# A change to a kernel

A Trainium2 kernel in Tile. Each change is traced through the code before it is run; then its result is given, and at the end why.

## The inputs

From the reference program:

~~~python
D_MODEL = 1024
BATCH = 1
SEQ = 1024
DEPTH = 1
GRID_W = 64
EPS = 1e-6
ATTN_HEADS = 8
ATTN_KV_HEADS = 2
ATTN_HEAD_DIM = 64
ATTN_WIDTH = ATTN_HEADS * ATTN_HEAD_DIM
KV_WIDTH = ATTN_KV_HEADS * ATTN_HEAD_DIM
Q_BLOCK = 128
ROPE_THETA = 10000.0
MLSTM_HEADS = 4
MLSTM_HEAD_DIM = 128
MLSTM_WIDTH = MLSTM_HEADS * MLSTM_HEAD_DIM
MLSTM_CHUNK = 64
CONV_WIDTH = 5
N_GATES = 4 * MLSTM_HEADS
FORGET_BIAS_LO = 3.0
FORGET_BIAS_HI = 6.0
MIX_WIDTH = ATTN_WIDTH + MLSTM_WIDTH
IN_PROJ_WIDTH = ATTN_WIDTH + 2 * KV_WIDTH + 4 * MLSTM_WIDTH + N_GATES
FFN_HIDDEN = 256 * ((8 * D_MODEL + 3 * 256 - 1) // (3 * 256))
HEAD_DIM = 64
MIX_WIDTH_2 = D_MODEL
FOX_HEADS = (MIX_WIDTH_2 // 2) // HEAD_DIM
SWA_Q_HEADS = (MIX_WIDTH_2 // 2) // HEAD_DIM
SWA_KV_HEADS = 2
SWA_GROUP = SWA_Q_HEADS // SWA_KV_HEADS
WINDOW = 128
RMS_EPS = 1e-6
FOX_W = FOX_HEADS * HEAD_DIM
SWA_W = SWA_Q_HEADS * HEAD_DIM
SWA_KV_W = SWA_KV_HEADS * HEAD_DIM
_drawn_inputs = setup_inputs
def setup_inputs(seed=0):
    out = dict(first_inputs(seed))
    for name, value in second_inputs(seed + 1).items():
        if name != "x":
            out[name + "_2"] = value
    return out
def setup_inputs(seed=0):
    import zlib
    import numpy as np
    out = dict(_drawn_inputs(seed))
    spreads = {}
    factors = {'norm_mix_g': 8.0,
     'q_norm_g': 8.0,
     'k_norm_g': 8.0,
     'conv_b': 200.0,
     'mlstm_norm_g': 33.208,
     'norm_ffn_g': 3.961,
     'final_norm_g': 8.108,
     'sinks_2': 64.0,
     'b_ada_2': 5.733,
     'g_pre_2': 3.399,
     'g_post_2': 13.622}
    for name, (base, spread) in spreads.items():
        noise = np.random.default_rng([zlib.crc32(name.encode()), seed]).standard_normal(out[name].shape)
        drawn = base * np.exp(spread * noise) if base else spread * noise
        out[name] = jnp.asarray(drawn.astype(out[name].dtype))
    for name, factor in factors.items():
        out[name] = (out[name] * factor).astype(out[name].dtype)
    return out
~~~

## The kernel

This version passes the check below. Parts that the changes do not touch are left out, as marked.

~~~python
import math
from contextlib import ExitStack
import numpy as np
import concourse.bass as bass
import concourse.tile as tile
from concourse import mybir
F32 = mybir.dt.float32
F32R = mybir.dt.float32r
BF16 = mybir.dt.bfloat16
I32 = mybir.dt.int32
AF = mybir.ActivationFunctionType
ALU = mybir.AluOpType
# ... lines 13 to 15 left out
P = 128
D = 1024
S = 1024
NT = S // P
NK = D // P
# ... lines 21 to 29 left out
SX = 'B'
NPT = 6
FOXBANKS = dict(A=2, B=2, C=1, O=1)
FOXBANKS2 = dict(A=2, B=3, O=1)
PROGRAM = ("z4 z5 q0 z0 L0 S00 S01 S02 S03 S04 S05 S06 S07 F00 F01 F02 F03 z6 z7 q1 z1 L1 S10 S11 S12 S13 S14 S15 S16 S17 "
           "F10 F11 F12 F13 q2 z2 L2 q3 z3 B F20 F21 F22 F23 L3 F30 F31 F32 F33")
YORDER = (4, 5, 0, 1, 6, 7, 2, 3)
class Kernel:
    def __init__(self, tc, ins, out):
        self.tc, self.nc, self.i, self.out = tc, tc.nc, ins, out
    def dbg(self, name, ap):
        if name in DIAG:
            self.nc.sync.dma_start(DIAG[name], ap)
    def pool(self, name, bufs=1, space=None, side=None):
        kw = {"name": name, "bufs": bufs}
        if space is not None:
            kw["space"] = space
        else:
            kw["side"] = side or "right"
            kw["reuse_waits"] = "tile"
        return self.tc.tile_pool(**kw)
    def store(self, dst, src):
        getattr(self.nc, STQ).dma_start(dst, src)
    def raw(self):
        return self.wp.tile([P, 1056], F32, name="wr", tag="wr", bufs=2)
# ... lines 55 to 63 left out
            hi, lo = (self.w2.tile([P, 1056], F32R, name=x, tag=x, bufs=4) for x in ("vh", "vl"))
# ... lines 65 to 76 left out
    def mm3(self, ps, l, r, first, last):
        mm = self.nc.tensor.matmul
        mm(ps, l[0], r[0], start=first, stop=False)
        mm(ps, l[0], r[1], start=False, stop=False)
        mm(ps, l[1], r[0], start=False, stop=last)
    def banks(self, **n):
        self.pst.close()
        self.pn = n
        self.pp = self.pst.enter_context(self.tc.tile_pool(name="ps_" + "".join(n), bufs=1, space=PSUM, reuse_waits="tile"))
    def ps(self, tag):
        return self.pp.tile([P, 1024 if tag == "A" else 512], F32, name="ps" + tag, tag=tag, bufs=self.pn[tag])
    def psA(self):
        return self.ps("A")
    def psB(self):
        return self.ps("B")
    def psC(self):
        return self.ps("C")
    def rstd(self, pool, ss, n, scale, tag):
        nc = self.nc
        t = pool.tile([P, n], F32, name=f"rs_{tag}", tag=f"rs_{tag}", bufs=2)
        nc.gpsimd.tensor_scalar(t, ss, scale, EPS, op0=ALU.mult, op1=ALU.add)
        nc.gpsimd.tensor_tensor(t, t, self.mhalf[:, 0:1].to_broadcast([P, n]), op=ALU.pow)
        return t
    def run(self):
        nc, tc = self.nc, self.tc
        with ExitStack() as st:
            e = st.enter_context
            self.cp = e(self.pool("const", side="left"))
            self.wp = e(self.pool("w", side="left"))
            self.left = e(ExitStack())
            self.right = e(ExitStack())
# ... lines 108 to 114 stand in the diff
            self.block2()
    def constants(self):
        nc, cp = self.nc, self.cp
        c = lambda n, name, dt=F32: cp.tile([P, n], dt, name=name)
        self.ident = c(P, "ident")
        nc.gpsimd.memset(self.ident, 0.0)
        nc.gpsimd.affine_select(out=self.ident, in_=self.ident, pattern=[[-1, P]], compare_op=ALU.not_equal,
                                fill=1.0, base=0, channel_multiplier=1)
        self.identr = c(P, "identr", F32R)
# ... lines 124 to 144 left out
    def cond(self, name):
        nc = self.nc
        t = self.cp.tile([P, NK], F32, name="cond_" + name)
# ... lines 148 to 150 left out
    def mod_sum(self, pool, cond, src, c0, n, tags, acc_tag):
        nc = self.nc
        acc = pool.tile([P, n], F32, name="acc", tag=acc_tag[0], bufs=acc_tag[1])
        for k in range(NK):
            tag, bufs = tags[k % len(tags)]
            w = pool.tile([P, n], F32, name="wa", tag=tag, bufs=bufs)
            nc.sync.dma_start(w, src[k * P:(k + 1) * P, c0:c0 + n])
            if k == 0:
                nc.vector.tensor_scalar(acc, w, cond[:, 0:1], None, op0=ALU.mult)
            else:
                nc.vector.scalar_tensor_tensor(acc, w, cond[:, k:k + 1], acc, op0=ALU.mult, op1=ALU.add)
        return acc
    def mod_col(self, pool, cond, src, j, bias, n=512, tags=(("wa", 4),), acc_tag=("acc", 2)):
        nc = self.nc
        col = self.cp.tile([P, NK], F32, name=f"mod{j}_{src.tensor.name}")
        m = n // P
        for h in range(D // n):
            acc = self.mod_sum(pool, cond, src, j * D + h * n, n, tags, acc_tag)
            ps = self.ps(self.mt)
            for k in range(m):
                nc.tensor.matmul(ps[:, k:k + 1], acc[:, k * P:(k + 1) * P], self.ones[:, 0:1], start=True, stop=True)
            nc.vector.tensor_add(col[:, m * h:m * h + m], ps[:, :m], bias[:, j * NK + m * h:j * NK + m * h + m])
        return col
    def mod_row(self, pool, cond, src, j, bias_src, n=512, tags=(("wa", 4),), acc_tag=("acc", 2), row_pool=None, row_tag="mb"):
        nc = self.nc
        d = self.dp.tile([1, D], F32, name=f"drow{j}_{src.tensor.name}")
        for h in range(D // n):
            acc = self.mod_sum(pool, cond, src, j * D + h * n, n, tags, acc_tag)
            for q in range(0, n, 512):
                c = slice(h * n + q, h * n + q + 512)
                ps = self.ps(self.mt)
                nc.tensor.matmul(ps[0:1, :], self.ones[:, 0:1], acc[:, q:q + 512], start=True, stop=True)
                b = (row_pool or pool).tile([1, D], F32, name="mb", tag=row_tag, bufs=1)[:, :512]
                nc.sync.dma_start(b, bias_src[0:1, j * D + c.start:j * D + c.stop])
                nc.vector.tensor_add(b, ps[0:1, :], b)
                self.store(d[:, c], b)
        return d
    def gcol(self, name, sc):
        nc = self.nc
        t = self.cp.tile([P, NK], F32, name="G_" + name)
        nc.sync.dma_start(t, self.i[name])
        nc.vector.scalar_tensor_tensor(t, sc, 1.0, t, op0=ALU.add, op1=ALU.mult)
        return t
    def h_tiles(self, ks=range(NK), halves=range(2)):
        mk = lambda n: self.hp.tile([P, 512], F32R, name=n, tag="h", bufs=self.hbufs)
        return {(x, k): (mk(f"hh{x}{k}"), mk(f"hl{x}{k}")) for x in halves for k in ks}
    def sumsq(self, pool, x, scale=1.0):
        nc = self.nc
        junk = pool.tile([P, D], F32, name="junk", tag="junk", bufs=1)
        ss = pool.tile([P, 1], F32, name="ss", tag="ss", bufs=2)
        nc.scalar.activation(junk, x, AF.Square, accum_out=ss)
        return ss
# ... lines 203 to 209 stand in the diff
            nc.scalar.activation(f, ps, AF.Identity, scale=G[:, k:k + 1], bias=sh[:, k:k + 1])
            hi, lo = hT[t4, k]
            nc.vector.tensor_copy(hi, f)
            nc.vector.tensor_sub(lo, f, hi.bitcast(F32))
    def proj_tok(self, hT, groups, t):
        c = slice(t % 4 * P, (t % 4 + 1) * P)
        for k in range(NK):
            l = [x[:, c] for x in hT[t // 4, k]]
            mm = self.nc.tensor.matmul
# ... lines 219 to 221 left out
            for ps, r in groups:
                mm(ps, l[1], r[k][0], start=False, stop=(k == NK - 1))
    def proj_T(self, hT, page, half, ps, width=P):
        for k in range(NK):
            s = slice(k * width, (k + 1) * width)
            self.mm3(ps, (page[0][:, s], page[1][:, s]), hT[half, k], k == 0, k == NK - 1)
    def pages_tok(self, src, per, width, wide=True):
        r = []
        for p in range(src.shape[0]):
            hi, lo = self.page(src[p], per * width, wide=wide if wide is not None else p >= 2)
            for q in range(per):
                s = slice(q * width, (q + 1) * width)
                r.append((hi[:, s], lo[:, s]))
        return r
    def block1(self):
# ... lines 237 to 241 left out
        hT = self.h_tiles()
        with self.pool("p0") as p0:
            xs = [p0.tile([P, D], F32, name="x0", tag="x0", bufs=4) for t in range(NT)]
            def norm(t):
                x = xs[t]
                nc.sync.dma_start(x, i["x"][t * P:(t + 1) * P, :])
                ss = self.sumsq(p0, x)
                r = self.rstd(p0, ss, 1, 1.0 / D, "n")
                nc.vector.tensor_scalar(x, x, r[:, 0:1], None, op0=ALU.mult)
            sc1 = self.mod_col(p0, cond, i["w_ada"], 1, bada, tags=(("wa", 12),))
            for t in range(4):
                norm(t)
            sh1 = self.mod_col(p0, cond, i["w_ada"], 0, bada, tags=(("wa", 12),))
            G1 = self.gcol("norm_mix_g", sc1)
            self.to_hT(p0, xs[:4], 0, G1, sh1, hT)
            for t in range(4, 8):
                norm(t)
            self.to_hT(p0, xs[4:], 1, G1, sh1, hT)
        self.dbg("hT0", hT[0, 0][0].bitcast(F32))
        self.banks(X=2, B=2, C=2, F=2)
        for n in "XXBBCCFF":
            self.ps(n)
        self.mt = self.st = "F"
        with self.pool("mem") as self.pe, self.pool("mem2") as p:
            for n, b in (("W", 3), ("st", 1), ("yq1", 1), ("yk1", 1), ("yq0", 1), ("yk0", 1)):
                self.pe.tile([P, D], F32, name=n, tag=n, bufs=b)
# ... lines 268 to 275 left out
            kw = {"n": D, "tags": (("Mb", 3), ("hsum", 2)), "acc_tag": ("og", 3)}
            g1_d = self.mod_row(p, cond, i["w_ada"], 2, i["b_ada"], row_pool=self.pe, row_tag="st", **kw)
            sc2 = self.mod_col(p, cond, i["w_ada"], 4, bada, **kw)
            sh2 = self.mod_col(p, cond, i["w_ada"], 3, bada, **kw)
            g2_d = self.mod_row(p, cond, i["w_ada"], 5, i["b_ada"], row_pool=self.pe, row_tag="st", **kw)
# ... lines 281 to 283 left out
            for h in range(5):
# ... lines 285 to 294 left out
                if h in (2, 3):
                    for n in "qk":
                        self.pe.tile([P, D], F32, name="done", tag=f"y{n}{h % 2}", bufs=1)
                if prev:
                    ym_d.append(self.mem_end(p, prev, og[h - 1]))
                prev = cur
        with self.pool("a1p") as p:
            for n, w in (("stk", 1024), ("xn8", 512), ("yr8", 512), ("yr28", 512), ("sq8", 512)):
                p.tile([P, w], F32, name=n, tag=n, bufs=1 if n == "sq8" else 2)
            q_d, k_d, v1_d = self.qkv1(p, hT)
        self.left.close()
        self.hp, self.hbufs = self.left.enter_context(self.pool("h2", side="left")), 32
        self.banks(A=2, B=3, O=1)
# ... lines 308 to 317 stand in the diff
        v_d = self.dp.tile([4, P, NT, P], F32, name="v_d")
        gb = p.tile([P, NT, 16], F32, name="gb")
        gbias = p.tile([P, 16], F32, name="gbias")
        nc.sync.dma_start(gbias, i["gate_b"].to_broadcast([P, 16]))
        w = self.pages_tok(i["w_vg"], 2, 528)
        for t in range(NT):
            for half in range(2):
                ps = self.psC()
                c = slice(half * 264, (half + 1) * 264)
# ... lines 327 to 331 left out
                self.store(v_d[2 * half:2 * half + 2, :, t, :].rearrange("h p d -> p h d"), v)
        return v_d, gb
    def proj_ogate(self, p, hT, ng, h):
        nc = self.nc
        page = self.page(self.i["w_o"][h], 1024)
        og = p.tile([P, S], F32, name="og", tag="og", bufs=3)
        for half in range(2):
# ... lines 339 to 343 left out
    def conv_pair(self, p, hT, cw, h):
        nc = self.nc
        r = []
        for n in (2 * h, 2 * h + 1):
            page = self.page(self.i["w_qk"][n], 1024)
            xp = self.pe.tile([P, S + 64], F32, name="xp", tag="xp", bufs=1)[:, :S + 4]
            nc.vector.memset(xp[:, 0:2], 0.0)
            nc.vector.memset(xp[:, S + 2:], 0.0)
# ... lines 352 to 355 left out
            y = self.pe.tile([P, S], F32, name="y", tag="y" + "qk"[n % 2] + str(h % 2), bufs=1)
            nc.scalar.activation(y, xp[:, 0:S], AF.Identity, scale=cw[:, n, 0:1], bias=cw[:, n, 5:6])
            for j in range(1, 5):
                nc.vector.scalar_tensor_tensor(y, xp[:, j:j + S], cw[:, n, j:j + 1], y, op0=ALU.mult, op1=ALU.add)
            t = xp[:, 0:S]
            nc.scalar.activation(t, y, AF.Tanh)
            nc.vector.scalar_tensor_tensor(y, t, 1.0, y, op0=ALU.add, op1=ALU.mult)
            self.dbg(f"conv{n}", y[:, :512])
            r.append(y)
# ... lines 365 to 384 left out
    def mem_gates(self, p, gb):
# ... lines 386 to 393 left out
        ps = self.psB()
# ... lines 395 to 401 left out
        for d in range(2):
# ... lines 403 to 406 left out
            step = self.w2.tile([4, 1056], F32, name="step", tag="vh", bufs=4)[:, :S]
            nc.gpsimd.memset(step, 0.0)
            sv = step.rearrange("p (c t) -> p c t", t=P)
            X = self.w2.tile([4, 1056], F32, name="X", tag="vl", bufs=4)
            M = X[:, 0:S]
            Mv = M.rearrange("p (c t) -> p c t", t=P)
            mc, mL = X[:, S:S + 8], X[:, S + 8:S + 16]
            src, dst = (slice(0, NT - 1), slice(1, NT)) if d == 0 else (slice(1, NT), slice(0, NT - 1))
            nc.vector.tensor_copy(sv[:, dst, 0 if d == 0 else P - 1], gp[0:4, src])
            for half in range(2):
                ps = self.psB()
# ... lines 418 to 421 left out
            r, q = (M, step) if d == 0 else (M[:, ::-1], step[:, ::-1])
# ... lines 423 to 426 left out
            self.store(md[d], X[:, :1040])
            Xs.append(M)
        Mcol = self.psB()
# ... lines 430 to 436 left out
        for d in range(2):
            for h in range(4):
                nc.sync.dma_start(mm[:, d, h, :], md[d][h:h + 1, S:S + 16].to_broadcast([P, 16]))
# ... lines 440 to 447 left out
        for n, v in (("b", b), ("acol", a), ("fl", fl), ("ws", ws)):
            self.dbg("g_" + n, v)
        return {"a": a, "fl": fl, "ws": ws, "mm": mm, "dec": dec, "md": md}
    def mem_start(self, p, h, qk, v_d, g):
# ... lines 452 to 458 left out
        for half in range(2):
            ps = self.psB()
# ... lines 461 to 464 left out
        kw = [self.w2.tile([P, 1056], F32, name="kw", tag="vh", bufs=4)[:, :S].rearrange("p (c t) -> p c t", t=P) for d in range(2)]
        for half in range(2):
            ps = self.psB()
            for c in range(4):
                nc.tensor.transpose(ps[:, c * P:(c + 1) * P], k3[:, half * 4 + c, :], self.ident)
            for d in range(2):
                for c in range(4):
                    cc = half * 4 + c
                    nc.scalar.activation(kw[d][:, cc, :], ps[:, c * P:(c + 1) * P], AF.Copy, scale=col[d]("ws")[:, cc:cc + 1])
        return {"h": h, "q3": q3, "v1": v1, "col": col, "st": st, "kw": kw, "W": {}, "qw": {}, "C": {}}
    def mem_prep(self, p, m, d, g):
        nc = self.nc
        h, v1, col, kw = m["h"], m["v1"], m["col"], m["kw"]
        Mb = p.tile([P, NT, P], F32, name="Mb", tag="Mb", bufs=3)
        getattr(nc, MBQ).dma_start(Mb, g["md"][d][h:h + 1, 0:S].rearrange("o (c t) -> o c t", t=P).to_broadcast([P, NT, P]))
# ... lines 480 to 490 left out
        for n in range(0, NT - 1, 3):
            ps = self.ps(SX)
            cs = order[n:min(n + 3, NT - 1)]
            for x, c in enumerate(cs):
                nc.tensor.matmul(ps[:, x * 129:(x + 1) * 129], kw[d][:, c, :], v1[:, c, :], start=True, stop=True)
# ... lines 496 to 535 left out
    def mem_end(self, p, m, og):
        nc = self.nc
        h, hsum = m["h"], m["hsum"]
        self.dbg(f"hsum{h}", hsum)
# ... lines 540 to 543 left out
        r = self.rstd(p, ss, NT, 1.0 / P, "m")
        nc.vector.tensor_tensor(hsum, hsum, r.unsqueeze(2).to_broadcast([P, NT, P]), op=ALU.mult)
        ym = self.dp.tile([2, P, S], F32, name=f"ym_d{h}")
        hi = hsum.rearrange("p c t -> p (c t)")
        for half in range(2):
# ... lines 549 to 554 left out
        self.store(ym[0], hi)
        self.store(ym[1], og)
        self.dbg(f"ymem{h}", hi)
        return ym
    def rope_tile(self, p, ps, n, tab, r, half):
# ... lines 560 to 569 left out
        nc.vector.tensor_tensor(v3(y), v3(xn), tab[:, 0:1, :].to_broadcast([P, n, 64]), op=ALU.mult)
        y2 = p.tile([P, w], F32, name=f"yr2{n}", bufs=2 if n == 8 else 1)
        na = 32 // half
        for a in range(na):
            sw = lambda ap: ap[:, :w].rearrange("p (h a b c) -> p h a b c", a=na, b=2, c=half)[:, :, a]
            tb = tab[:, 1:2, a * 2 * half:(a + 1) * 2 * half].rearrange("p o (b c) -> p o b c", c=half)
# ... lines 576 to 578 left out
    def q_stack(self, p, y, q_d, t, scale=1.0):
# ... lines 580 to 583 left out
        for half in range(2):
# ... lines 585 to 590 left out
            self.store(q_d[half * 4:half * 4 + 4, :, t * P:(t + 1) * P].rearrange("h p t -> p h t"), o)
    def k_stack(self, p, y, k_d, t):
# ... lines 593 to 602 left out
        self.store(k_d[:, :, t * P:(t + 1) * P].rearrange("h p t -> p h t"), o)
    def qkv1(self, p, hT):
        nc, i, dp = self.nc, self.i, self.dp
        q_d = dp.tile([8, P, S], F32, name="q_d")
        k_d = dp.tile([4, P, S], F32, name="k_d")
        v_d = dp.tile([P, NT, 256], F32, name="v1_d")
        if True:
# ... lines 610 to 616 left out
            for which in (1, 0):
                w = self.pages_tok(i["w_q"], 2, 512, None) if which == 0 else self.pages_tok(i["w_kv"], 4, 256, False)
                nh = 8 if which == 0 else 2
                n = nh * 64
                for t in range(NT):
                    ps = self.psC()
                    self.proj_tok(hT, [(ps if which == 0 else ps[:, :256], w)], t)
# ... lines 624 to 627 left out
                    r = self.rstd(p, ss[:, :nh], nh, 1.0 / 64, f"a{which}")
                    tab = p.tile([P, 2, 64], F32, name="tab", bufs=2)
                    nc.sync.dma_start(tab, i["rope1"][t])
                    nc.gpsimd.tensor_tensor(tab, tab, gk if which else gq, op=ALU.mult)
                    y = self.rope_tile(p, ps, nh, tab, r, 16)
                    if which == 0:
                        self.q_stack(p, y, q_d, t)
                    else:
# ... lines 636 to 638 left out
                        self.store(v_d[:, t, :], v.rearrange("p j d -> p (j d)").bitcast(F32))
        return q_d, k_d, v_d
    def attn1(self, p, q_d, k_d, v_d, ym_d):
        nc = self.nc
        V = p.tile([P, NT, 2, P], F32R, name="V1")
        nc.gpsimd.dma_start(V.rearrange("p t j d -> p t (j d)"), v_d.bitcast(F32R))
        yT = {}
        for hp in range(4):
# ... lines 647 to 653 left out
            yT.update(y)
            for qp in range(4):
                O = []
                for x in range(2):
# ... lines 658 to 668 left out
                    O.append(self.pv(pt, NT, NT, lambda kt: V[:, kt, j, :]))
# ... lines 670 to 673 left out
            self.dbg(f"yT{hp}", y[0, hp][0][:, :256].bitcast(F32))
        for h in range(4):
            y = self.h_tiles(ks=[4 + h])
            yT.update(y)
            for half in range(2):
                for x in range(2):
                    nc.gpsimd.dma_start(y[half, 4 + h][x], ym_d[h][x][:, half * 512:(half + 1) * 512].bitcast(F32R))
        return yT
    def rope2_tables(self, p):
        nc, i = self.nc, self.i
        pi_ = p.tile([P, NT], I32, name="pos_i")
        nc.sync.dma_start(pi_, i["positions_2"])
        pos = p.tile([P, NT], F32, name="pos")
# ... lines 687 to 696 stand in the diff
            u = 2.0 ** (math.floor(math.log2(rest)) - 6)
            parts.append(math.floor(rest / u) * u)
            rest -= parts[-1]
        parts.append(rest)
        big = 12582912.0
        for w in range(2):
            nc.vector.tensor_scalar(kk, ang, 1 / two_pi, 0.0 if w == 0 else 0.25, op0=ALU.mult, op1=ALU.add)
            nc.vector.tensor_scalar(kk, kk, big, big, op0=ALU.add, op1=ALU.subtract)
            for n, c in enumerate(parts):
                nc.vector.scalar_tensor_tensor(r, kk, -c, ang if n == 0 else r, op0=ALU.mult, op1=ALU.add)
            if w == 1:
                nc.vector.tensor_scalar(r, r, math.pi / 2, None, op0=ALU.add)
            nc.vector.tensor_scalar(r, r, 3.1415925, -3.1415925, op0=ALU.min, op1=ALU.max)
            if w == 0:
                nc.scalar.activation(tab[:, :, 1, 32:], r, AF.Sin)
                nc.vector.tensor_scalar(tab[:, :, 1, 0:32], tab[:, :, 1, 32:], -1.0, None, op0=ALU.mult)
            else:
                nc.scalar.activation(tab[:, :, 0, 0:32], r, AF.Sin)
                nc.vector.tensor_copy(tab[:, :, 0, 32:], tab[:, :, 0, 0:32])
        self.rope2_d = self.dp.tile([NT, P, P], F32, name="rope2_d")
        self.store(self.rope2_d.rearrange("t p n -> p t n"), tab.rearrange("p t x d -> p t (x d)"))
        self.dbg("rope2", tab)
    def load_r(self, p, ds, tag, bufs=2):
        r = []
        for x, d in enumerate(ds):
            t = p.tile([P, S], F32R, name=f"{tag}{x}", tag=tag, bufs=bufs)
            self.nc.gpsimd.dma_start(t, d.bitcast(F32R))
            r.append(t)
# ... lines 725 to 727 left out
    def soft(self, p, s, nm, n, u, pt, scale=1.0):
        nc = self.nc
        w = n * P
        pr = s if scale < 0 else p.tile([P, S], F32, name="pr", tag="pr", bufs=3)
# ... lines 732 to 735 left out
        for k0 in range(0, n, 4):
            m = min(4, n - k0)
            ps = self.psB()
# ... lines 739 to 742 left out
    def pv(self, pt, n0, n1, V):
        nc = self.nc
        o = self.ps("O")
        for kt in range(n1):
            c = slice(0 if kt < n0 else P, 256)
            for x in range(2):
                nc.tensor.matmul(o[:, c], V(kt), pt[x][kt // 4][:, kt % 4, c], start=(kt == 0 and x == 0), stop=(kt == n1 - 1 and x == 1))
# ... lines 750 to 752 left out
        f = p.tile([P, 256], F32, name="of", tag="of", bufs=2)
# ... lines 754 to 758 left out
    def row(self, p, src, name):
        t = p.tile([P, D], F32, name=name)
        self.nc.sync.dma_start(t, src.to_broadcast([P, D]))
        return t
    def out_groups(self, p, yT, src, post, korder=range(NK)):
        mm = self.nc.tensor.matmul
        w = []
        for ch in range(2):
            for q in range(4):
                hi, lo = self.page(src[ch][q], 1024, wide=2 <= ch * 4 + q < 6, own=p if ch * 4 + q >= 6 else None)
# ... lines 769 to 793 stand in the diff
        xp = self.xst.enter_context(self.pool("x2"))
        self.x2 = [xp.tile([P, D], F32, name=f"x2_{t}") for t in range(NT)]
        hT = {}
        with self.pool("o1") as p:
            g1 = self.row(p, g1_d, "g1")
            for t in range(NT):
                nc.sync.dma_start(self.x2[t], i["x"][t * P:(t + 1) * P, :])
            xh = []
            G2 = self.gcol("norm_ffn_g", sc2)
            def post(t, c, ps):
                m = p.tile([P, 512], F32, name="mix", bufs=2)
                nc.vector.tensor_mul(m, ps, g1[:, c])
                x = self.x2[t]
                nc.vector.tensor_add(x[:, c], x[:, c], m)
                if c.stop == D:
                    self.dbg(f"x2_{t}", x)
                    ss = self.sumsq(p, x)
                    r = self.rstd(p, ss, 1, 1.0 / D, "n")
                    n = p.tile([P, D], F32, name="xh", bufs=4)
                    nc.vector.tensor_scalar(n, x, r[:, 0:1], None, op0=ALU.mult)
                    xh.append(n)
                    if t % 4 == 3:
                        hT.update(self.h_tiles(halves=[t // 4]))
                        self.to_hT(p, xh[-4:], t // 4, G2, sh2, hT)
            self.out_groups(p, yT, i["w_out"], post)
        return hT
# ... lines 820 to 831 stand in the diff
            def load(f):
                return self.page(i["w_gate"][f], 1024, wide=True), self.page(i["w_up"][f], 1024)
            def group(g):
                fs = (2 * g, 2 * g + 1)
                out = [[p.tile([P, S], F32R, name=f"f{x}", tag="f", bufs=8) for x in "hl"] for f in fs]
                if g == 0:
                    w = [load(f) for f in fs]
                    for half in range(2):
                        for x in range(2):
# ... lines 841 to 847 left out
            def down(g, fo):
                n = len(fo)
                w = [self.page(i["w_down"][2 * g + x], 1024, g2, wide=True) for x in range(n)]
                for t in range(NT):
# ... lines 852 to 857 left out
                                s = slice(half * 512, (half + 1) * 512)
                                nc.tensor.matmul(ps[:, s], l[a], w[x][b][:, s], start=first, stop=last)
                    nc.vector.tensor_add(self.x2[t], self.x2[t], ps)
            prev = None
            for g in range(NF // 2):
                fo = group(g)
                if g == NF // 2 - 1:
                    down(g - 1, prev + fo)
                elif prev is not None:
# ... lines 867 to 879 stand in the diff
        nc, i, dp = self.nc, self.i, self.dp
        x_d = dp.tile([NT, P, D], F32, name="x_d")
        self.left.close()
        V = self.left.enter_context(self.pool("v2", side="left")).tile([P, NT, 2, P], F32R, name="V2")
        hst = ExitStack()
# ... lines 885 to 912 stand in the diff
        self.y_d = [dp.tile([P, 2, S], F32, name=f"y_d{c}") for c in range(8)]
        self.z_d = [dp.tile([P, S], F32, name=f"z_d{c}") for c in range(8)]
        self.npt = NPT
        self.banks(**FOXBANKS)
        with ExitStack() as st:
            e = st.enter_context
            bg = e(self.pool("bg2"))
            with self.pool("fox") as p:
                nb = p.tile([P, P], BF16, name="nband")
                nc.vector.tensor_scalar(nb, self.band[:, P:], -1.0, None, op0=ALU.mult)
                sinks = self.swa_sinks(p)
                for w in PROGRAM.split():
# ... lines 925 to 929 left out
                    elif w == "B":
                        self.banks(**FOXBANKS2)
                    elif w[0] == "L":
                        self.fox_load(p, n[0], qf_d, kf_d, vf_d, c_d)
                    elif w[0] == "F":
                        self.fox_step(p, n[0], n[1], nb)
                    else:
                        self.swa_block(p, n[1], n[0], qs_d, ks_d, V, sinks)
        hst.close()
        self.hp = self.left.enter_context(self.pool("h4", side="left"))
        yT = {}
        for n in YORDER:
            y = self.hp.tile([P, 2, S], F32R, name=f"y{n}")
            nc.gpsimd.dma_start(y, self.y_d[n].bitcast(F32R))
            for half in range(2):
                yT[half, n] = [y[:, a, half * 512:(half + 1) * 512] for a in range(2)]
            self.dbg(f"fox{n}", y[:, 0, :512].bitcast(F32))
        self.banks(A=2, B=4)
        self.w2 = self.right.enter_context(self.pool("w2b"))
        self.out2(yT, x_d)
    def proj_vf(self, p, hT):
        nc, i = self.nc, self.i
        vf_d = self.dp.tile([8, P, NT, P], F32, name="vf_d")
        c_d = self.dp.tile([8, S], F32, name="c_d")
        w = self.pages_tok(i["w_vf"], 2, 520)
        fl = p.tile([P, NT, 8], F32, name="fl2")
        fb = p.tile([P, 8], F32, name="fb2")
        nc.sync.dma_start(fb, i["b_fgate_2"].to_broadcast([P, 8]))
        for t in range(NT):
            ab = self.psA()
            a, b = ab[:, :512], ab[:, 512:]
            self.proj_tok(hT, [(a[:, :256], [(x[:, :256], y[:, :256]) for x, y in w]),
                               (b[:, :264], [(x[:, 256:], y[:, 256:]) for x, y in w])], t)
            vs = p.tile([P, 8, P], F32R, name="vs", bufs=2)
            for x, ps in enumerate((a, b)):
                self.split(vs[:, 4 * x:4 * x + 4, 0:64], vs[:, 4 * x:4 * x + 4, 64:],
                           ps[:, :256].rearrange("p (h d) -> p h d", d=64), 0.5)
            self.store(vf_d[:, :, t, :].rearrange("h p d -> p h d"), vs.bitcast(F32))
            nc.vector.tensor_add(fl[:, t, :], b[:, 256:264], fb)
        lf = p.tile([P, 64], F32, name="lf2")
        self.log_sigmoid(p, lf, fl.rearrange("p t h -> p (t h)"), 64, "f")
        rows = p.tile([8, S], F32, name="frow")
        for half in range(2):
            ps = self.ps(self.mt)
            for c in range(4):
                t = half * 4 + c
                nc.tensor.transpose(ps[0:8, c * P:(c + 1) * P], lf[:, t * 8:(t + 1) * 8], self.ident)
            nc.scalar.activation(rows[:, half * 512:(half + 1) * 512], ps[0:8, :], AF.Copy)
        nc.vector.tensor_tensor_scan(rows, self.ones[0:8, 0:1].to_broadcast([8, S]), rows, 0.0, op0=ALU.mult, op1=ALU.add)
        self.store(c_d, rows)
        self.dbg("cum", rows)
        return vf_d, c_d
    def qkv2(self, p, hT, V):
# ... lines 983 to 989 stand in the diff
            for t in range(NT):
                ps = self.psC()
                self.proj_tok(hT, [(ps if which == 0 else ps[:, :256], w)], t)
                tab = p.tile([P, 2, 64], F32, name="tab", bufs=2)
                nc.sync.dma_start(tab.rearrange("p x d -> p (x d)"), self.rope2_d[t])
                y = self.rope_tile(p, ps, nh, tab, None, 32)
                if which == 0:
                    self.q_stack(p, y, qs_d, t, QS)
# ... lines 998 to 1004 stand in the diff
            page = self.page(self.i["w_zqk"][8 + 2 * hp + m], 1024)
            for half in range(2):
                ps = self.psC()
                self.proj_T(hT, page, half, ps)
                cs = slice(half * 512, (half + 1) * 512)
                hi = p.tile([P, 512], F32R, name="shi", bufs=2)
                lo = p.tile([P, 512], F32R, name="slo", bufs=2)
                self.split(hi, lo, ps, -QS if m == 0 else 1.0)
                hf, lf = hi.bitcast(F32), lo.bitcast(F32)
                for x in range(2):
                    h = 2 * hp + x
                    r = slice(x * 64, (x + 1) * 64)
                    if m == 0:
                        self.store(qf_d[h][0:64, cs], hf[r, :])
                        self.store(qf_d[h][64:P, cs], lf[r, :])
                    else:
                        for a, v in ((0, hf), (1, lf)):
                            for b in range(2):
                                self.store(kf_d[h, a][b * 64:(b + 1) * 64, cs], v[r, :])
    def proj_z(self, p, hT, c, dst):
        nc = self.nc
        page = self.page(self.i["w_zqk"][c], 1024)
        for half in range(2):
# ... lines 1028 to 1032 left out
            self.store(dst[:, half * 512:(half + 1) * 512], z)
    def fox_load(self, p, hp, qf_d, kf_d, vf_d, c_d):
        nc = self.nc
        T = lambda name, n, dt=F32R: p.tile([P] + n, dt, name=name, tag=name, bufs=2)
        q, k, v, cb = ([T(*a) for _ in range(2)] for a in (("q", [S]), ("k", [2, S]), ("vf", [NT, P]), ("cb", [S], F32)))
        for x in range(2):
# ... lines 1039 to 1041 left out
            nc.gpsimd.dma_start(v[x], vf_d[h].bitcast(F32R))
            nc.sync.dma_start(cb[x], c_d[h:h + 1, :].to_broadcast([P, S]))
        self.fox = q, k, v, cb
    def fox_step(self, p, hp, qp, nb):
# ... lines 1046 to 1051 left out
        for x in range(2):
            pt = self.pt_tiles(p, 2 * qp + 2)
            for u in range(2):
# ... lines 1055 to 1065 left out
                sp = p.tile([P, S], F32, name="sp", tag="sp", bufs=3)
# ... lines 1067 to 1070 left out
            O.append(self.pv(pt, 2 * qp + 1, 2 * qp + 2, lambda kt: v[x][:, kt, :]))
# ... lines 1072 to 1075 left out
        for a in range(2):
            self.store(self.y_d[hp][:, a, cs], yy[a].bitcast(F32))
# ... lines 1078 to 1084 left out
    def swa_block(self, p, b, j, qs_d, ks_d, V, sinks):
# ... lines 1086 to 1092 left out
        nc.gpsimd.dma_start(q, qs_d[4 * j:4 * j + 4, :, c].rearrange("h p t -> p h t").bitcast(F32R))
        k = p.tile([P, 2, 256], F32R, name="sk", tag="sk", bufs=2)
        nc.gpsimd.dma_start(k[:, :, :w], ks_d[2 * j:2 * j + 2, :, (b - 1 + first) * P:(b + 1) * P].rearrange("x p t -> p x t").bitcast(F32R))
# ... lines 1096 to 1119 left out
        for kt in range(n):
            ps = self.psB()
# ... lines 1122 to 1124 left out
            for a in range(2):
                nc.tensor.matmul(o, V[:, b - 1 + first + kt, j, :], pt[a][:, kt, :], start=(kt == 0 and a == 0), stop=(kt == n - 1 and a == 1))
# ... lines 1127 to 1135 left out
        for a in range(2):
            for x in range(2):
                self.store(self.y_d[4 + 2 * j + x][:, a, c], yy[a][:, x, :].bitcast(F32))
    def out2(self, yT, x_d):
        nc, i = self.nc, self.i
        with self.pool("o2") as p:
            gp = self.row(p, self.gate_d, "gate")
            gpo = self.row(p, i["g_post_2"], "gpost")
            nc.vector.tensor_mul(gp, gp, gpo)
            ys = [p.tile([P, D], F32, name=f"y_{t}") for t in range(NT)]
            s2 = p.tile([P, 2, NT], F32, name="s2")
            def post(t, c, ps):
                ch = c.start // 512
                j = p.tile([P, 512], F32, name="jk", bufs=1)
                nc.scalar.activation(j, ps, AF.Square, accum_out=s2[:, ch, t:t + 1])
                nc.vector.tensor_copy(ys[t][:, c], ps)
                if ch == 1:
                    x = p.tile([P, D], F32, name="xo", bufs=2)
                    nc.sync.dma_start(x, x_d[t])
                    ss = p.tile([P, 1], F32, name="ssy", bufs=2)
                    nc.vector.tensor_add(ss, s2[:, 0, t:t + 1], s2[:, 1, t:t + 1])
                    r = self.rstd(p, ss, 1, 1.0 / D, "n")
                    nc.vector.scalar_tensor_tensor(ys[t], ys[t], r[:, 0:1], gp, op0=ALU.mult, op1=ALU.mult)
                    nc.vector.tensor_add(ys[t], ys[t], x)
                    self.store(self.out[t * P:(t + 1) * P, :], ys[t])
            self.out_groups(p, yT, i["w_out_2"], post, YORDER)
def arrays_of(v):
    A = np.ascontiguousarray
    f = {n: np.asarray(a) for n, a in v.items()}
    chunks = lambda w: A(w.reshape(NK, P, -1, P).transpose(2, 1, 0, 3).reshape(-1, P, D))
    tok = lambda w, per: A(w.reshape(NK // per, per, P, -1).transpose(0, 2, 1, 3).reshape(NK // per, P, -1))
    cols = lambda b: A(b.reshape(-1, P).T)
    r = {}
    r["x"] = A(f["x"].reshape(S, D))
    r["c"], r["c_2"] = cols(f["c"]), cols(f["c_2"])
    for n in ("w_ada", "w_ada_2"):
        r[n] = A(f[n][0])
    for n in ("b_ada", "b_ada_2"):
        r[n] = A(f[n].reshape(1, -1))
        r[n + "_c"] = cols(f[n])
    for n in ("norm_mix_g", "norm_ffn_g", "g_pre_2", "mlstm_norm_g"):
        r[n] = cols(f[n])
    for n in ("q_norm_g", "k_norm_g", "gate_b", "final_norm_g", "b_fgate_2", "sinks_2", "g_post_2"):
        r[n] = A(f[n].reshape(1, -1))
# ... lines 1180 to 1182 left out
    r["w_qk"] = A(qk[[0, 4, 1, 5, 2, 6, 3, 7]])
# ... lines 1184 to 1186 left out
    r["conv"] = A(cw[:, [0, 4, 1, 5, 2, 6, 3, 7]].transpose(2, 1, 0))
    for n in ("w_out", "w_out_2"):
        r[n] = A(np.stack([tok(f[n][0][:, h * 512:(h + 1) * 512], 2) for h in range(2)]))
    r["w_gate"], r["w_up"] = chunks(f["w_gate"][0]), chunks(f["w_up"][0])
    r["w_down"] = A(f["w_down"].reshape(NF, P, D))
# ... lines 1192 to 1198 left out
    r["w_zqk"] = A(np.concatenate([chunks(za), chunks(zb), np.stack([q, k], 1).reshape(8, P, D)], 0))
    r["positions_2"] = A(f["positions_2"].reshape(NT, P).T)
    t = np.arange(S)
    fr = (np.float32(10000.0) ** (-np.arange(0, 32, 2, dtype=np.float32) / np.float32(32))).astype(np.float32)
    tab = np.zeros((S, 2, 2, 2, 16), np.float32)
    for a, p in enumerate((t // 64, t % 64)):
        ang = (p.astype(np.float32)[:, None] * fr[None]).astype(np.float64)
        tab[:, 0, a] = np.cos(ang)[:, None]
        tab[:, 1, a, 0], tab[:, 1, a, 1] = -np.sin(ang), np.sin(ang)
    r["rope1"] = A(tab.reshape(NT, P, 2, 64))
    r["freq2"] = (np.float32(10000.0) ** (-np.arange(32, dtype=np.float32) / np.float32(32))).astype(np.float32).reshape(1, 32)
    return r
def kernel(**inputs):
# ... lines 1212 to 1219 left out
    out = nc.dram_tensor("out_0_dram", (S, D), F32, kind="ExternalOutput").ap()
# ... lines 1221 to 1223 left out
    return r.results[0]["out_0_dram"].reshape(1, S, D)
~~~

## The check

Each version is built for the chip and then run in the instruction-level simulator with its race detector on. The run must end, and the outputs must be finite and agree with the reference within bounds. A version can fail by a data race, a semaphore race, a deadlock, NaN or inf, wrong values, a read of memory that it has not written, or a refusal by the build. The simulator fills memory that was never written with NaN and refuses most reads of bytes that still belong to an earlier tile. Tile gives a tile its slot at its first write; tiles of one tag take their slots in the order in which the code first writes them, while other ready work may be reordered; a deadlock over slots is found when the kernel is built.

## Change 1, to the kernel above

~~~diff
--- before.py
+++ after.py
@@ -108,7 +108,7 @@
             self.w2 = self.right.enter_context(self.pool("w2"))
             self.pst = e(ExitStack())
             self.banks(B=3, C=4, M=1)
-            self.mt = "M"
+            self.mt, self.tt = "M", "B"
             self.dp = e(self.pool("dram", space=DRAM))
             self.constants()
             self.block1()
@@ -203,7 +203,7 @@
     def to_hT(self, pool, xh, t4, G, sh, hT):
         nc = self.nc
         for k in range(NK):
-            ps = self.psB()
+            ps = self.ps(self.tt)
             for q in range(4):
                 nc.tensor.transpose(ps[:, q * P:(q + 1) * P], xh[q][:, k * P:(k + 1) * P], self.ident)
             f = pool.tile([P, 512], F32, name="hf", tag="hf", bufs=2)
@@ -308,10 +308,11 @@
         self.npt = 8
         with self.pool("a1") as p:
             yT = self.attn1(p, q_d, k_d, v1_d, ym_d)
-        self.banks(A=2, B=4)
+        self.banks(A=2, B=2, T=2)
+        self.tt = "T"
         hT = self.out1(yT, g1_d, sc2, sh2)
         self.banks(A=2, B=3, M=1)
-        self.mt = "M"
+        self.mt, self.tt = "M", "B"
         self.ffn(hT, g2_d)
     def proj_vg(self, p, hT):
         nc, i = self.nc, self.i
@@ -687,10 +688,9 @@
         nc.vector.tensor_copy(pos, pi_)
         fr = p.tile([P, 32], F32, name="freq")
         nc.sync.dma_start(fr, i["freq2"].to_broadcast([P, 32]))
-        t = lambda n: p.tile([P, NT, 32], F32, name=n)
-        ang, kk, r = t("ang"), t("kk"), t("rr")
+        ang, kk, r = p.tile([P, 4, NT, 32], F32, name="ang", tag="acc", bufs=1).rearrange("p n t f -> n p t f")[0:3]
         nc.vector.tensor_tensor(ang, pos.unsqueeze(2).to_broadcast([P, NT, 32]), fr.unsqueeze(1).to_broadcast([P, NT, 32]), op=ALU.mult)
-        tab = p.tile([P, NT, 2, 64], F32, name="tab2")
+        tab = p.tile([P, NT, 2, 64], F32, name="tab2", tag="wa", bufs=1)
         two_pi, parts = 2 * math.pi, []
         rest = two_pi
         for q in range(4):
@@ -769,25 +769,23 @@
                 for x in range(2):
                     w.append((hi[:, x * 512:(x + 1) * 512], lo[:, x * 512:(x + 1) * 512]))
         c = [slice(0, 512), slice(512, 1024)]
-        for ch in range(2):
-            if ch == 0:
-                ps = [self.psB() for _ in range(4)]
-            else:
+        for half, ch in ((0, 0), (0, 1), (1, 0), (1, 1)):
+            if (half, ch) == (0, 0):
                 a, b = self.psA(), self.psA()
                 ps = [a[:, c[0]], a[:, c[1]], b[:, c[0]], b[:, c[1]]]
-            for k in korder:
+                for k in korder:
+                    for t in range(4):
+                        l = [x[:, t * P:(t + 1) * P] for x in yT[half, k]]
+                        self.mm3(ps[t], l, w[ch * NK + k], k == korder[0], k == korder[-1])
                 for t in range(4):
-                    l = [x[:, t * P:(t + 1) * P] for x in yT[0, k]]
-                    self.mm3(ps[t], l, w[ch * NK + k], k == korder[0], k == korder[-1])
-            for t in range(4):
-                post(t, c[ch], ps[t])
-        for t in range(4):
-            for ch in range(2):
-                ps = self.psB()
-                for k in korder:
-                    l = [x[:, t * P:(t + 1) * P] for x in yT[1, k]]
-                    self.mm3(ps, l, w[ch * NK + k], k == korder[0], k == korder[-1])
-                post(4 + t, c[ch], ps)
+                    post(t, c[ch], ps[t])
+            else:
+                for t in range(4):
+                    ps = self.psB()
+                    for k in korder:
+                        l = [x[:, t * P:(t + 1) * P] for x in yT[half, k]]
+                        self.mm3(ps, l, w[ch * NK + k], k == korder[0], k == korder[-1])
+                    post(half * 4 + t, c[ch], ps)
     def out1(self, yT, g1_d, sc2, sh2):
         nc, i = self.nc, self.i
         self.xst = ExitStack()
@@ -820,12 +818,14 @@
     def ffn(self, hT, g2_d):
         nc, i = self.nc, self.i
         with self.pool("ffn") as p:
+            for n, w, x in (("f", S, 8), ("sl", 512, 2)):
+                p.tile([P, w], F32, name=n, tag=n, bufs=x)
             g2 = self.row(p, g2_d, "g2")
             def up(f, pages, half, out):
                 a, b = self.psB(), self.psB()
                 self.proj_T(hT, pages[0], half, a)
                 self.proj_T(hT, pages[1], half, b)
-                s = p.tile([P, 512], F32, name="sl", bufs=2)
+                s = p.tile([P, 512], F32, name="sl", tag="sl", bufs=2)
                 nc.scalar.activation(s, a, AF.Silu)
                 nc.vector.tensor_mul(s, s, b)
                 self.split(out[0][:, half * 512:(half + 1) * 512], out[1][:, half * 512:(half + 1) * 512], s)
@@ -867,13 +867,14 @@
                     down(g - 1, prev)
                 prev = fo
                 if g == 1:
-                    kw = {"tags": (("wa", 2),), "acc_tag": ("acc", 1)}
+                    kw = {"n": D, "tags": (("wa", 1),), "acc_tag": ("acc", 1)}
                     c2 = self.cond("c_2")
                     b2 = self.cp.tile([P, 24], F32, name="bada2")
                     nc.sync.dma_start(b2, i["b_ada_2_c"])
                     self.sc_b = self.mod_col(p, c2, i["w_ada_2"], 1, b2, **kw)
                     self.sh_b = self.mod_col(p, c2, i["w_ada_2"], 0, b2, **kw)
-                    self.gate_d = self.mod_row(p, c2, i["w_ada_2"], 2, i["b_ada_2"], **kw)
+                    self.rope2_tables(p)
+                    self.gate_d = self.mod_row(p, c2, i["w_ada_2"], 2, i["b_ada_2"], row_pool=p, row_tag="acc", **kw)
         for t in range(NT):
             self.dbg(f"x3_{t}", self.x2[t])
     def block2(self):
@@ -885,28 +886,28 @@
         self.hp, self.hbufs = hst.enter_context(self.pool("h3", side="left")), 32
         hT = {}
         with self.pool("n2") as p:
+            p.tile([P, 512], F32, name="hf", tag="hf", bufs=2)
+            G = self.gcol("g_pre_2", self.sc_b)
             fg = self.row(p, i["final_norm_g"], "fg")
-            G = self.gcol("g_pre_2", self.sc_b)
-            xh = []
             for t in range(NT):
                 x = self.x2[t]
                 r = self.rstd(p, self.sumsq(p, x), 1, 1.0 / D, "n")
-                nc.vector.scalar_tensor_tensor(x, x, r[:, 0:1], fg, op0=ALU.mult, op1=ALU.mult)
-                self.store(x_d[t], x)
-                self.dbg(f"x4_{t}", x)
-                r = self.rstd(p, self.sumsq(p, x), 1, 1.0 / D, "n")
-                n = p.tile([P, D], F32, name="xh", bufs=4)
-                nc.vector.tensor_scalar(n, x, r[:, 0:1], None, op0=ALU.mult)
-                xh.append(n)
+                x4 = p.tile([P, D], F32, name="x4", tag="x4", bufs=3)
+                nc.vector.scalar_tensor_tensor(x4, x, r[:, 0:1], fg, op0=ALU.mult, op1=ALU.mult)
+                self.store(x_d[t], x4)
+                self.dbg(f"x4_{t}", x4)
+                r = self.rstd(p, self.sumsq(p, x4), 1, 1.0 / D, "n")
+                nc.vector.tensor_scalar(x, x4, r[:, 0:1], None, op0=ALU.mult)
                 if t % 4 == 3:
                     hT.update(self.h_tiles(halves=[t // 4]))
-                    self.to_hT(p, xh[-4:], t // 4, G, self.sh_b, hT)
+                    self.to_hT(p, self.x2[t - 3:t + 1], t // 4, G, self.sh_b, hT)
         self.xst.close()
         self.banks(A=1, B=3, C=2, M=1)
+        for n in "BBBACCM":
+            self.ps(n)
         with self.pool("b2p") as p:
-            vf_d, c_d = self.proj_vf(p, hT)
             self.st = "B"
-            qs_d, ks_d = self.qkv2(p, hT, V)
+            qs_d, ks_d, vf_d, c_d = self.qkv2(p, hT, V)
         self.right.close()
         qf_d = dp.tile([8, P, S], F32, name="qf_d")
         kf_d = dp.tile([8, 2, P, S], F32, name="kf_d")
@@ -983,7 +984,6 @@
         nc, i = self.nc, self.i
         qs_d = self.dp.tile([8, P, S], F32, name="qs_d")
         ks_d = self.dp.tile([4, P, S], F32, name="ks_d")
-        self.rope2_tables(p)
         for which in (1, 0):
             w = self.pages_tok(i["w_qs"], 2, 512) if which == 0 else self.pages_tok(i["w_kvs"], 4, 256, False)
             nh = 8 if which == 0 else 2
@@ -998,7 +998,9 @@
                 else:
                     self.k_stack(p, y, ks_d, t)
                     self.split(V[:, t, :, 0:64], V[:, t, :, 64:128], ps[:, 128:256].rearrange("p (j d) -> p j d", d=64), 0.5)
-        return qs_d, ks_d
+            if which:
+                vf_d, c_d = self.proj_vf(p, hT)
+        return qs_d, ks_d, vf_d, c_d
     def proj_qkf(self, p, hT, hp, qf_d, kf_d):
         nc = self.nc
         for m in range(2):
~~~

### Trace

1. Hunks in the diff's order.
 a. `run`: sets `self.tt = "B"` beside `self.mt = "M"`.
 b. `to_hT`: PSUM tag comes from `self.tt` instead of `psB()`.
 c. `block1` tail: banks `A=2, B=2, T=2`, `tt = "T"` for `out1`; then `A=2, B=3, M=1`, `mt = "M"`, `tt = "B"`.
 d. `rope2_tables`: `ang, kk, r` become three slices of one tile under tag `acc`, bufs 1; `tab` goes to tag `wa`, bufs 1.
 e. `out_groups`: new order of halves and chunks; the first group uses two A tiles, the rest one B tile per t.
 f. `ffn`: tags `f` and `sl` declared up front.
 g. `ffn`, g == 1: `n = D`, `wa` 1 buf, `acc` 1 buf, `rope2_tables(p)` moved in, `mod_row` with `row_pool=p, row_tag="acc"`.
 h. `block2`: `x4` with 3 buffers, normalised rows written back over `x2`, `hf` declared, PSUM tags declared.
 i. `qkv2`: drops `rope2_tables`, calls `proj_vf` between the kv and q passes, returns four values.

2. PSUM sums. A is 1024 fp32, two banks of 2 KiB; the other tags are one bank. `A=2, B=2, T=2` gives 4+2+2 = 8. `A=2, B=3, M=1` gives 4+3+1 = 8. `A=1, B=3, C=2, M=1` gives 2+3+2+1 = 8. All fit in the eight banks that the Trainium skill states per partition.

3. Is `self.tt` always a tag of the open pool? The first `to_hT` runs under `B=3, C=4, M=1` with tt = B. `out1` runs under a pool with T. `n2` in `block2` still has the `ffn` banks, with tt = B. Each lookup `self.pn[tag]` finds its key.

4. `out_groups`. First trip (0,0): a and b give four one-bank regions, and each `mm3` chain starts at `korder[0]` and stops at `korder[-1]`; the interleaved chains lie in separate banks, so no start flag clears another chain's bits. Trip (0,1): t = 0..3, one B tile each, `post(t, c[1], ps)`. Trips (1,0) and (1,1): `post(4..7, ...)`. In `out1`, `c.stop == D` occurs first in (0,1), after the c[0] adds. At t = 3 `xh` holds four entries, and at t = 7 the next four. In `out2`, `s2[:, 0, t]` is written in the chunk 0 trip before chunk 1 reads it.

5. Do the `h` slots suffice in `out1`? yT holds 8 × 2 × 2 = 32 tiles, equal to `hbufs`. The new half 0 needs 16 tiles at t = 3. The 16 tiles `yT[0, k]` have their last readers in (0,0) and (0,1). The matmuls of (0,1) for t = 3 come before the `post` that needs the slots. The freed slots come from those tiles, as half 0 is consumed first. No cycle appears.

6. `rope2_tables` shapes. The `ang` tile has 4·8·32 = 1024 fp32 per partition, the size of `acc` with n = 1024. `tab` has 8·2·64 = 1024 fp32, the size of `wa`. The rearrange puts n first, and unpacking `[0:3]` gives three [P, 8, 32] views if such a view can be iterated. No printed line settles that directly, so nothing rests on it. The slices are disjoint and written before read: `ang` by `tensor_tensor`, `kk` by `tensor_scalar`, `r` by the n = 0 step.

7. `mod_col` with n = D: m = 8, one trip h = 0. `acc` is written over k = 0..7, with one `wa` slot; each `wa` tile is read by one vector instruction and then freed. Then `ps(M)`, eight matmuls into columns 0..7, and one add. `acc` is released after the eighth matmul, which needs no other slot. The `sc_b` and `sh_b` calls and then `ang` take the `acc` slot in turn, and each can release it: `ang` is last read by the sine work, which does not need `acc`.

8. `mod_row` with n = D. `range(D // n)` has one trip, h = 0. `acc = self.mod_sum(...)` takes the single `acc` slot of pool `p`. Then `range(0, 1024, 512)` has two trips, q = 0 and q = 512.
 Trip q = 0: `ps = self.ps(self.mt)` with mt = "M", bufs 1. The matmul reads `acc[:, 0:512]`. Then `b = (row_pool or pool).tile([1, D], F32, name="mb", tag=row_tag, bufs=1)` with row_pool = p and row_tag = "acc". The first write of `b` is `nc.sync.dma_start(b, bias_src[...])`.
 Trip q = 512: a second M tile, a matmul reading `acc[:, 512:1024]`, a second `b`.

9. Question: can the first `b` obtain its slot? Tag `acc` has one slot, held by the sum tile. That tile is released only after all its accessors, the last being the q = 512 matmul.
 Can that matmul run first, since other ready work may be reordered? It is the first write of a second M tile. Tag M has one slot under `self.banks(A=2, B=3, M=1)`, held by the q = 0 tile. That tile's last reader is `nc.vector.tensor_add(b, ps[0:1, :], b)`.
 That add reads `b` after the bias DMA, which waits for the `acc` slot. The ring is: bias DMA → release of sum → q = 512 matmul → release of first M tile → add → bias DMA. No member can start first.

10. Tested against the earlier forms. The `block1` calls also use n = D, but with `row_tag="st"` in `self.pe` and `mt = "F"` with F = 2, so the row and the sum do not share a slot. Before this change the call in `ffn` had n = 512, one q per sum, and row tag `mb`. Both separations are lost here. The `bufs=1` values in both tile calls agree, and `pool` and `row_pool` are the same object `p`, so there is no second slot.

11. Remaining places. `block2`: `x4` is written, stored, squared and scaled into `x`; the second rstd reads `x4`, so x4 reaches `x_d` unnormalised by the second step, as intended. `to_hT` takes `self.x2[t - 3:t + 1]`, t = 3 gives 0..3 and t = 7 gives 4..7. `self.xst.close()` comes after those reads. In `qkv2`, `proj_vf` runs with `psA` (A=1), `mt` = M and `st` = B, all present. `self.rope2_d` is created in `ffn`, before `qkv2` reads it. `proj_vf` no longer precedes `self.st = "B"`; the pool has B.

12. Weighing. The ring of step 9 does not depend on timing, since every edge is a slot or data dependence that holds on any schedule. It lies in slot assignment, so it should be met when the kernel is built, ahead of any run-time symptom. The only earlier rival would be a trace-time refusal of the unpacked view in step 6, which nothing printed supports. The forecast is a deadlock over the `acc` slot and the single M bank in the gate row's `mod_row`.

Verdict before the run: it deadlocks (chance of passing: 4 in 100).

### Result

The version deadlocked.

~~~text
DeadlockException: Deadlock detected!
Tile mb_8038 (needed by I-8039, InstDMACopy from kernel.py::184) is waiting for a slot of tag 'acc' of pool 'ffn' (bufs=1); all of that tag's slots are held by acc_8011.
Tile psM_8042 (needed by I-8043, InstMatmult from kernel.py::182) is waiting for a slot of tag 'M' of pool 'ps_ABM' (bufs=1); all of that tag's slots are held by psM_8036.
Tile wr_12786 (needed by I-12787, InstDMACopy from kernel.py::58) is waiting for a slot of tag 'wr' (without tag= or offset=, a tile's tag is its name) of pool 'w' (bufs=2); all of that tag's slots are held by wr_12774, wr_12780.
Tile vh_12776 (needed by I-12778, InstActivation from kernel.py::67) is waiting for a slot of tag 'vh' (without tag= or offset=, a tile's tag is its name) of pool 'w2' (bufs=4); all of that tag's slots are held by vh_12265, vh_12271, vh_12277, vh_12283.
If the tiles on a line above must be live at the same time, raise bufs= for their tag or give some of them another tag.
  line 1223, in kernel: with _tile.TileContext(nc, schedule_with_timeline_sim=True) as tc:
~~~

## Trying a fix

Step 9 found it: `mb_8038` waits for the one `acc` slot of `ffn`, held by `acc_8011`; `psM_8042` waits for the one M slot, held by `psM_8036`. The `wr` and `vh` lines are likely downstream. The row needs a tag other than its sum's; `wa` is idle by then.

~~~diff
--- before.py
+++ after.py
@@ -875,5 +875,5 @@
                     self.sh_b = self.mod_col(p, c2, i["w_ada_2"], 0, b2, **kw)
                     self.rope2_tables(p)
-                    self.gate_d = self.mod_row(p, c2, i["w_ada_2"], 2, i["b_ada_2"], row_pool=p, row_tag="acc", **kw)
+                    self.gate_d = self.mod_row(p, c2, i["w_ada_2"], 2, i["b_ada_2"], row_pool=p, row_tag="wa", **kw)
         for t in range(NT):
             self.dbg(f"x3_{t}", self.x2[t])
~~~

The last `wa` tile is freed once its multiply-add ends, so the first row gets its slot, the add frees M, and the second matmul follows. The second row waits only for the first row's store. Both row and weight tile are 1024 fp32 wide, so `ffn` does not grow. `tab2` leaves `wa` after its store, before the gate weights need it. A later slot fault hidden behind this ring remains possible but looks unlikely. Chance of passing: 88 in 100.

The patched version passed the check.

The run confirms that the ring is gone and that nothing hidden behind it fails the check; the patched version was not run on a chip. It does not isolate the `wr` and `vh` waits, whose link to the ring was inferred over left-out lines. The patch cures the fault and leaves `acc` and `wa` at one slot each; the row shares `wa` instead of `acc`. The bias row can no longer load while a weight tile holds `wa`.

## Why change 1 failed

The one slot of a tag is freed only after its tile's last access, so no access to that tile may depend on a tile that waits for that slot. Before the change, 512-column sums left no later trip reading the sum, and the row had its own tag, `mb`. With `wa`, the holder's last reader is a vector instruction that completes the sum and needs no row.

On a chip. The build stops while the instructions are being ordered, so no program exists and nothing reaches a chip.

The trace in hindsight. The forecast was right, and by the real cause: step 9 decided it, and the message names the same two slots.

Step 6 left open whether the `[0:3]` slice unpacks into three views. The patched version keeps that line and passed, so the doubt is settled. Step 5 argued that the `h` slots of half 0 are freed in time; the patched version keeps that order too. No second fault showed. The trace did not foresee the `wr` and `vh` waits; they did not recur once the ring was gone, which fits consequences of it.

To carry over. When a tile must wait for a slot of its tag, follow the remaining accesses to the tiles that hold the tag's slots, those in later loop trips included: check that at least one holder can be released without waiting, directly or through other work, on the tile that needs the slot.
